# A change to a kernel

A Trainium2 kernel in raw Bass. Each change is traced through the code before it is run; then its result is given, and at the end why.

## The inputs

From the reference program:

~~~python
D_MODEL = 1024
BATCH = 1
SEQ = 512
DEPTH = 2
DEC_BATCH = 1
DEC_SEQ = 32
PAST_LEN = 512
CHUNK = 64
Q_BLOCK = 128
D_FF = 2816
N_SUB = 3
MLA_HEADS = 8
MLA_NOPE = 64
MLA_ROPE = 32
MLA_V = 64
Q_RANK = 256
KV_RANK = 128
MLA_IN = Q_RANK + KV_RANK + MLA_ROPE
RET_HEADS = 8
RET_DK = 64
RET_DV = 64
RET_IN = 2 * RET_HEADS * RET_DK + 2 * RET_HEADS * RET_DV
D_IN = MLA_IN + RET_IN
D_MIX = MLA_HEADS * MLA_V + RET_HEADS * RET_DV
ROPE_BASE = 10000.0
EPS = 1e-6
MLA_SCALE = (MLA_NOPE + MLA_ROPE) ** -0.5
RET_SCALE = RET_DK ** -0.5
NEG_INF = -1e30
kernel_name = "hybrid_mla_retention_streaming_step"
_drawn_inputs = setup_inputs
def setup_inputs(seed: int = 0) -> dict:
    key = jax.random.key(seed)
    ks = jax.random.split(key, 24)
    f32 = jnp.float32
    nrm = lambda k, shape, scale: jax.random.normal(k, shape, f32) * scale
    return {
        'x_prompt': nrm(ks[0], (BATCH, SEQ, D_MODEL), 1.0),
        'x_sample': nrm(ks[1], (DEC_BATCH, DEC_SEQ, D_MODEL), 1.0),
        'cache_kv_latent': nrm(ks[2], (DEPTH, DEC_BATCH, PAST_LEN, KV_RANK), 1.0),
        'cache_k_rope': nrm(ks[3], (DEPTH, DEC_BATCH, PAST_LEN, MLA_ROPE), 1.0),
        'state_ret': nrm(ks[4], (DEPTH, DEC_BATCH, RET_HEADS, RET_DK, RET_DV), 0.5),
        'c_prompt': nrm(ks[5], (BATCH, D_MODEL), 1.0),
        'c_sample': nrm(ks[6], (DEC_BATCH, D_MODEL), 1.0),
        'ada_w': nrm(ks[7], (DEPTH, D_MODEL, 3 * N_SUB * D_MODEL), 0.3 * D_MODEL ** -0.5),
        'ada_b': nrm(ks[8], (DEPTH, 3 * N_SUB * D_MODEL), 0.02),
        'norm_pre': 1.0 + nrm(ks[9], (DEPTH, N_SUB, D_MODEL), 0.05),
        'norm_post': 1.0 + nrm(ks[10], (DEPTH, N_SUB, D_MODEL), 0.05),
        'ffn_w1': nrm(ks[11], (DEPTH, 2, D_MODEL, D_FF), D_MODEL ** -0.5),
        'ffn_w3': nrm(ks[12], (DEPTH, 2, D_MODEL, D_FF), D_MODEL ** -0.5),
        'ffn_w2': nrm(ks[13], (DEPTH, 2, D_FF, D_MODEL), D_FF ** -0.5),
        'w_in': nrm(ks[14], (DEPTH, D_MODEL, D_IN), D_MODEL ** -0.5),
        'q_norm': 1.0 + nrm(ks[15], (DEPTH, Q_RANK), 0.05),
        'kv_norm': 1.0 + nrm(ks[16], (DEPTH, KV_RANK), 0.05),
        'w_uq': nrm(ks[17], (DEPTH, Q_RANK, MLA_HEADS * (MLA_NOPE + MLA_ROPE)), Q_RANK ** -0.5),
        'w_uk': nrm(ks[18], (DEPTH, KV_RANK, MLA_HEADS * MLA_NOPE), KV_RANK ** -0.5),
        'w_uv': nrm(ks[19], (DEPTH, KV_RANK, MLA_HEADS * MLA_V), KV_RANK ** -0.5),
        'w_out': nrm(ks[20], (DEPTH, D_MIX, D_MODEL), D_MIX ** -0.5),
    }
def setup_inputs(seed=0):
    import zlib
    import numpy as np
    out = dict(_drawn_inputs(seed))
    spreads = {}
    factors = {'cache_k_rope': 3.931, 'norm_post': 3.379, 'q_norm': 8.0}
    for name, (base, spread) in spreads.items():
        noise = np.random.default_rng([zlib.crc32(name.encode()), seed]).standard_normal(out[name].shape)
        drawn = base * np.exp(spread * noise) if base else spread * noise
        out[name] = __import__('jax').numpy.asarray(drawn.astype(out[name].dtype))
    for name, factor in factors.items():
        out[name] = (out[name] * factor).astype(out[name].dtype)
    return out
~~~

## The kernel

This version passes the check below. Parts that the changes do not touch are left out, as marked.

~~~python
from contextlib import ExitStack
import numpy as np
import concourse.bass as bass
from concourse import mybir
F32 = mybir.dt.float32
F32R = mybir.dt.float32r
BF16 = mybir.dt.bfloat16
ALU = mybir.AluOpType
ACT = mybir.ActivationFunctionType
AX = mybir.AxisListType
P = 128
D = 1024
DEPTH = 2
NP_, NS = 512, 32
T = NP_ + NS
# ... lines 16 to 22 left out
HEADS = 8
NOPE, ROPE, VD = 64, 32, 64
Q_RANK, KV_RANK = 256, 128
RDK = 64
EPS = 1e-6
MLA_SCALE = float((NOPE + ROPE) ** -0.5)
RET_SCALE = float(RDK ** -0.5)
# ... lines 30 to 43 left out
ADA_RING = 4
ADA_A = 48
ADA_B = 24
COL_A = 2 * ADA_A // ADA_RING + 8
COL_B = 2 * ADA_B // ADA_RING + 4
# ... lines 49 to 54 stand in the diff
    def at(self, layer, n):
        return layer * self.per_layer + (self.before + n)
def streaming_trunk(nc, a, o):
    ctx = ExitStack()
    with ctx:
        def sb(name, shape, dt=F32):
            return ctx.enter_context(nc.sbuf_tensor(name, shape, dt))
        def overlay(alternatives):
            made, size = {}, 0
            for group in alternatives:
                with ExitStack() as scope:
                    total = 0
# ... lines 67 to 72 stand in the diff
                            name, shape, dt = item
                            made[name] = scope.enter_context(nc.sbuf_tensor(name, shape, dt))
                            total += int(np.prod(shape[1:])) * 4
                    size = max(size, total)
            return made, size
        def signal(name, per_layer, before=0):
            return Signal(ctx.enter_context(nc.semaphore(name)), per_layer, before)
# ... lines 80 to 102 left out
        k_decay = sb("k_decay", [P, 4, 4, 2])
        k_decays = sb("k_decays", [NS, HEADS])
        cross = sb("cross", [P, 4, 2, NS])
        own_head = sb("own_head", [P, 4, NS])
        state_decay = sb("state_decay", [P, 4])
# ... lines 108 to 111 left out
        eps = sb("eps", [P, 1])
        neg_row = sb("neg_row", [P, 64])
        scratch = sb("scratch", [P, 24])
        hm, size = overlay([
            [("h_hi", [P, KD, TW], F32R), ("h_lo", [P, KD, TW], F32R)],
# ... lines 117 to 123 stand in the diff
        ])
        sb("h_space", [P, size // 4])
        h_hi, h_lo, o_ffn, ada_w = hm["h_hi"], hm["h_lo"], hm["o_ffn"], hm["ada_w"]
        decay, mla_hi, mla_lo, ret_hi, ret_lo = hm["decay"], hm["mla_hi"], hm["mla_lo"], hm["ret_hi"], hm["ret_lo"]
        um, size = overlay([
            [("u_hi", [P, FT, T], F32R), ("u_lo", [P, FT, T], F32R)],
# ... lines 130 to 137 stand in the diff
               ("prob", [P, 2, TRI], F32),
               ("o_lat", [P, 2, 512], F32), ("o_lats", [P, HEADS, NS], F32), ("cache_kv", [P, T], F32),
               ("cache_pe", [P, T], F32), ("cache_tok", [P, 4, P], F32)]]],
            [("o_mix", [P, KD, T], F32)],
        ])
        sb("u_space", [P, size // 4])
        u_hi, u_lo, kv, kpe, q_nope, q_pe = (um[n] for n in ("u_hi", "u_lo", "kv", "kpe", "q_nope", "q_pe"))
        ret_v, ret_g, kv_tok, w_ukv, ret_q, ret_k = (
# ... lines 146 to 152 stand in the diff
            um[n] for n in ("o_lats", "cache_kv", "cache_pe", "cache_tok", "o_mix"))
        ps = ctx.enter_context(nc.psum_tensor("ps", [P, 8, 512], F32))
        def pair(b):
            return ps[:, b:b + 2, 0:HT]
        def wide_pair(b):
# ... lines 158 to 163 left out
        w_used = signal("w_used", CH, 2)
# ... lines 165 to 185 left out
        z_ev = signal("z_ev", Z_C)
# ... lines 187 to 189 left out
        m_inv = signal("m_inv", 6)
        q_scaled = signal("q_scaled", 2)
# ... lines 192 to 198 left out
        uq_mm = signal("uq_mm", 6)
        gains_in = signal("gains_in", 1)
        uq_ev = signal("uq_ev", 8)
        ukv_in = signal("ukv_in", 1)
        tok_mm = signal("tok_mm", 7)
# ... lines 204 to 212 stand in the diff
        so_mm = signal("so_mm", 1)
        so_ev = signal("so_ev", 1)
        st_mm = signal("st_mm", 4)
        st_ev = signal("st_ev", 4 * 4)
        ret_prod = signal("ret_prod", 8)
        ret_high = signal("ret_high", 4)
        ret_low = signal("ret_low", 4)
        qa_mm = signal("qa_mm", HEADS)
        qa_ev = signal("qa_ev", HEADS)
        SU = 4 * HEADS + 2
# ... lines 223 to 228 left out
        pv_mm = signal("pv_mm", HEADS + 2)
        pv_ev = signal("pv_ev", HEADS + 2)
# ... lines 231 to 248 left out
        block = ctx.enter_context(nc.Block())
        @block.sync
        def _(sp):
            def load_ada(tile, slot):
                sp.dma_start(ada_w[:, slot, :], a["ada"][bass.ds(tile, 1)].rearrange("a p n -> p (a n)"))\
                    .then_inc(ada_landed[slot].sem, 16)
            def load_chunk(l, c, slot, src, width):
                sp.wait_ge(lo_done.sem, lo_done.at(l, c - 1))
                sp.dma_start(raw[:, slot, 0:width], src.rearrange("a p n -> p (a n)"))\
                    .then_inc(landed[slot].sem, 16)
            sp.dma_start(c_all[:, :, :], a["c"].partition_broadcast(P)).then_inc(c_in.sem, 16)
            for t in range(ADA_RING):
                load_ada(t, t)
            sp.dma_start(x[:, :, :], a["x"]).then_inc(x_in.sem, 16)
            consts = [(ident, "ident"), (half_ones, "half_ones"), (k_decay, "k_decay"), (k_decays, "k_decays"),
                      (cross, "cross"), (own_head, "own_head"), (state_decay, "state_decay"), (ada_b, "ada_b"), (g_pre, "g_pre"),
                      (g_post, "g_post"), (g_lat, "g_lat")]
            for t, n in consts:
                sp.dma_start(t[tuple([slice(None)] * len(t.shape))], a[n]).then_inc(const_in.sem, 16)
            for t in range(ADA_RING, 16):
                sp.wait_ge(ada_done.sem, 2 * (t - ADA_RING + 1))
                load_ada(t, t % ADA_RING)
            def ffn(l, s):
                base = FFN_C[s]
                with sp.Fori(0, UP_C // 2) as i:
# ... lines 274 to 276 left out
                def down(i, first_time=False, ada=True):
                    for k in range(4):
# ... lines 279 to 284 left out
                        for t in range(*tiles) if ada else ():
                            if not first_time or t >= ADA_RING:
                                sp.wait_ge(ada_done.sem, ada_done.at(l, 2 * first + 2 * per * i + 2 * (t - ADA_RING + 1)))
                            elif t == 0:
                                sp.wait_ge(w_used.sem, w_used.at(l, base + UP_C))
                            load_ada(l * MODS + 16 + first + i * per + t, t % ADA_RING)
                down(0, first_time=True)
                with sp.Fori(1, 4 - s) as i:
# ... lines 293 to 295 left out
            with sp.Fori(0, DEPTH) as l:
                ffn(l, 0)
                for c in range(MIX_C):
                    load_chunk(l, MIX_C0 + c, c % 2, a["w_mix"][bass.ds(l * MIX_C + c, 1)], KD * P)
                    if c == 1:
                        sp.wait_ge(w_used.sem, w_used.at(l, MIX_C0))
                        sp.dma_start(rope_tab[:, :, :], a["rope"]).then_inc(tables.sem, 16)
                        sp.dma_start(state_in[:, :, :], a["state"][bass.ds(l, 1)].rearrange("a p i v -> p (a i) v"))\
                            .then_inc(tables.sem, 16)
                    if c == Z_C + 1:
                        sp.wait_ge(w_used.sem, w_used.at(l, MIX_C0 + Z_C))
                        sp.dma_start(decay[:, :, :], a["decay"]).then_inc(decay_in.sem, 16)
                    if c == OUT_C0 + 1:
                        sp.wait_ge(kv_ready.sem, kv_ready.at(l, 1))
                        sp.dma_start(o["kv"][bass.ds(l, 1)].rearrange("a p n -> p (a n)"), kv[:, :]).then_inc(stored.sem, 16)
                        sp.wait_ge(rope.sem, rope.at(l, 3))
                        sp.dma_start(o["kpe"][bass.ds(l, 1)].rearrange("a p n -> p (a n)"), kpe[0:ROPE, :]).then_inc(stored.sem, 16)
                        sp.wait_ge(st_ev.sem, st_ev.at(l, 16))
                        sp.dma_start(o["state_p"][bass.ds(l, 1)].rearrange("a p i v -> p (a i) v"), state_p[:, :, :])\
# ... lines 315 to 321 stand in the diff
                            .then_inc(caches.sem, 16)
                        sp.dma_start(cache_tok[:, :, :], a["cache_tok"][bass.ds(l, 1)].rearrange("a p b r -> p (a b) r"))\
                            .then_inc(caches.sem, 16)
                ffn(l, 1)
            for new in x_new:
                sp.wait_ge(new.sem, new.at(DEPTH, 0))
            sp.dma_start(o["y"], x[:, :, :]).then_inc(y_out.sem, 16)
            sp.wait_ge(y_out.sem, 16)
            sp.wait_ge(stored.sem, stored.at(DEPTH, 0))
        @block.gpsimd
        def _(pool):
# ... lines 333 to 339 left out
            def add_square(l, j, m, buf):
                pool.wait_ge(out_sq.sem, out_sq.at(l, j * KD + m + 1))
                pool.wait_ge(sq_added.sem, sq_added.at(l, j * (KD - 1) + m))
                pool.tensor_tensor(squares[:, :], squares[:, :], tmp_s[:, buf, :], ALU.add).then_inc(sq_added.sem, 1)
            def add_first_squares(l, j):
                pool.wait_ge(out_sq.sem, out_sq.at(l, j * KD + 2))
                pool.tensor_tensor(squares[:, :], tmp_s[:, 0, :], tmp_s[:, 1, :], ALU.add).then_inc(sq_added.sem, 2)
            def add_odd(l, j):
                for m in range(1, KD - 1, 2):
                    pool.wait_ge(x_prod.sem, x_prod.at(l, j * 16 + 2 * m + 2))
                    pool.tensor_tensor(x[:, m, :], x[:, m, :], tmp_v[:, 1, :], ALU.add).then_inc(x_new[1].sem, 1)
# ... lines 351 to 380 left out
        def _(pe):
# ... lines 382 to 385 left out
            def tile3(bank, slot, kk, hi, lo, start, stop, half=HT):
                wh = w_hi[:, slot, kk * P:(kk + 1) * P]
                wl = w_lo[:, slot, kk * P:(kk + 1) * P]
                for t in range(2):
                    n = slice(t * half, (t + 1) * half)
                    pe.matmul(ps[:, bank + t, 0:half], wh, hi[:, n], start=start, stop=False)
                    pe.matmul(ps[:, bank + t, 0:half], wh, lo[:, n], start=False, stop=False)
                for t in range(2):
                    n = slice(t * half, (t + 1) * half)
                    last = pe.matmul(ps[:, bank + t, 0:half], wl, hi[:, n], start=False, stop=stop)
                return last
            def add_squares(src, bank, start, stop, mat):
                for t in range(2):
                    last = pe.matmul(ps[:, bank + t, 0:HT], mat[:, :], src[:, t * HT:(t + 1) * HT],
# ... lines 400 to 451 left out
            def mixer(l):
                pre_norm(l, 1)
                def z_tile(z, bank, slot, first):
# ... lines 455 to 457 left out
                    for k in range(KD):
                        if first:
                            pe.wait_ge(h_ready.sem, h_ready.at(l, H_AT[1] + 2 * k + 2))
                        last = tile3(bank, slot, k, h_hi[:, k, :], h_lo[:, k, :], k == 0, k == KD - 1)
                    last.then_inc(w_used.sem, 1)
                def norm_sum(n, buf, bank, start, stop, mat=ones):
                    pe.wait_ge(m_sq.sem, m_sq.at(l, n + 1))
                    add_squares(tmp_s[:, buf, :], bank, start, stop, mat).then_inc(m_sum.sem, 1)
# ... lines 466 to 476 left out
                for c in range(UQ_C):
                    pe.wait_ge(lo_done.sem, lo_done.at(l, MIX_C0 + Z_C + c + 1))
                    for oo in range(4):
# ... lines 480 to 484 left out
                        for k in range(2):
                            if n == 0:
                                pe.wait_ge(q_low.sem, q_low.at(l, k + 1))
                            last = tile3(2 * (n % 2), (Z_C + c) % 2, 2 * oo + k, qn_hi[:, k, :], qn_lo[:, k, :],
# ... lines 489 to 492 left out
                for b in range(5):
                    w = P if b < 4 else NS
                    bank = 4 + b % 4
                    if b == 4:
                        pe.wait_ge(tok_ev.sem, tok_ev.at(l, 1))
                    for i in range(4):
                        last = pe.transpose(ps[0:w, bank, i * P:(i + 1) * P], ret_v[:, i, b * P:b * P + w], ident[:, :])
# ... lines 500 to 508 left out
                pe.transpose(ps[0:NS, 6, 0:P], kv[:, 512:T], ident[:, :]).then_inc(tok_mm.sem, 1)
# ... lines 510 to 512 left out
                for i in range(4):
                    last = pe.transpose(ps[0:NS, 5, i * P:(i + 1) * P], ret_k[:, i, 512:T], ident[:, :])
                last.then_inc(kt_mm.sem, 1)
                for h in range(HEADS):
                    rows = slice(64 * (h % 2), 64 * (h % 2) + 64)
                    last = pe.matmul(ps[0:NS, h % 2, (h // 2) * NS:(h // 2 + 1) * NS], ret_k[rows, h // 2, 512:T],
                                     ret_q[rows, h // 2, 512:T], start=True, stop=True)
                last.then_inc(ss_mm.sem, 1)
                pe.wait_ge(tok_ev.sem, tok_ev.at(l, 7))
                pe.wait_ge(ss_mul.sem, ss_mul.at(l, 2))
                pe.wait_ge(tables.sem, tables.at(l, 32))
                for h in range(HEADS):
                    rows = slice(64 * (h % 2), 64 * (h % 2) + 64)
                    dst = ps[rows, 7, (h // 2) * NS:(h // 2 + 1) * NS]
# ... lines 527 to 539 stand in the diff
                        last = pe.transpose(ps[:, 4, b * P:(b + 1) * P], ret_k[:, i, b * P:(b + 1) * P], ident[:, :])
                    last.then_inc(kt_mm.sem, 1)
                def state_mm(i):
                    pe.wait_ge(kt_ev.sem, kt_ev.at(l, 2 + i))
                    if i:
                        pe.wait_ge(st_ev.sem, st_ev.at(l, 4 * i))
                    for b in range(4):
                        pe.matmul(ps[:, 5, 0:P], k_tok[:, b, :], v_tok[:, b, i * P:(i + 1) * P],
                                  start=b == 0, stop=b == 3)
# ... lines 549 to 579 stand in the diff
                    last.then_inc(qa_mm.sem, 1)
                    if h % 2:
                        n = h // 2
                        if n >= 2:
                            pe.wait_ge(m_root.sem, m_root.at(l, 2 + n - 1))
                        elif n == 0:
                            pe.wait_ge(st_ev.sem, st_ev.at(l, 16))
                        else:
                            pe.wait_ge(ro_ev.sem, ro_ev.at(l, 4))
                        norm_sum(3 + n, n % 2, 4 + 2 * (n % 2), True, True, half_ones)
                bank_exp = {0: 0, 1: 0, 2: 0, 3: 0}
                def scores(n):
# ... lines 592 to 595 left out
                    if kind == "p":
                        for j in range(4):
                            if n == 0:
                                pe.wait_ge(qa_ev.sem, qa_ev.at(l, HEADS))
                            if bank_exp[j]:
                                pe.wait_ge(sc_exp.sem, sc_exp.at(l, bank_exp[j]))
                            q = slice(j * P, (j + 1) * P)
# ... lines 603 to 612 left out
                    for t in range(2):
                        pe.wait_ge(sc_exp.sem, sc_exp.at(l, bank_exp[t]))
                        k = slice(t * HT, (t + 1) * HT)
# ... lines 616 to 620 left out
                def turned(n):
# ... lines 622 to 624 left out
                    for j in range(4 if kind == "p" else 1):
# ... lines 626 to 633 left out
                        if kind == "s":
                            pe.wait_ge(pv_ev.sem, pv_ev.at(l, n))
                            last = pe.transpose(ps[0:NS, 6, 0:P], prob[:, n % 2, 512:T], ident[:, :])
                        last.then_inc(at_mm.sem, 1)
                def values(n):
# ... lines 639 to 649 left out
                    else:
# ... lines 651 to 653 left out
                        last = pe.matmul(ps[:, 6, 0:P], kv_tok[0:NS, 4, :], pt[0:NS, n % 2, 512:512 + P],
                                         start=False, stop=True)
                    last.then_inc(pv_mm.sem, 1)
                def heads_out(n):
# ... lines 658 to 661 left out
                    rows = slice(64 * (h % 2), 64 * (h % 2) + 64)
# ... lines 663 to 676 left out
                for h in range(HEADS):
                    rows = slice(64 * (h % 2), 64 * (h % 2) + 64)
# ... lines 679 to 695 left out
        def _(act):
# ... lines 697 to 726 left out
            def pre_scale(l, j, next_chunk):
                act.wait_ge(columns.sem, columns.at(l, COL_A if j else 0))
                for v in range(2):
                    c = 3 * j * KD
                    nc.scalar.copy(h_hi[:, :, T + 2 * v:T + 2 * v + 2],
                                   mods[:, v, c:c + KD].unsqueeze(2).to_broadcast([P, KD, 2])).then_inc(h_high.sem, 1)
# ... lines 733 to 784 left out
            def mixer(l):
                pre_norm(l, 1, MIX_C0)
                def z_out(z, bank, dst, func=ACT.Copy):
                    act.wait_ge(w_used.sem, w_used.at(l, MIX_C0 + z + 1))
                    nc.scalar.activation(dst, pair(bank), func).then_inc(z_ev.sem, 1)
                def square(n, buf, src):
                    nc.scalar.activation(tmp_s[:, buf, :], src, ACT.Square).then_inc(m_sq.sem, 1)
                early = [zq[:, 0, :], zq[:, 1, :], kv[:, :], kpe[:, :], kpe_swap[:, :]]
                for z in range(Z_EARLY):
# ... lines 794 to 803 left out
                    if z == 4:
# ... lines 805 to 807 left out
                        for k in range(2):
                            act.wait_ge(q_scaled.sem, q_scaled.at(l, k + 1))
                            nc.scalar.copy(qn_hi[:, k, :], tmp_v[:, k, :]).then_inc(q_high.sem, 1)
                for first, tensors in ((Z_EARLY, (ret_q, ret_k)), (Z_EARLY + 8, (ret_v, ret_g))):
# ... lines 812 to 822 left out
                uq_dst = [q_nope[:, n, :] for n in range(4)] + [q_pe[:, n, :] for n in range(2)] + \
                         [q_pe_swap[:, n, :] for n in range(2)]
# ... lines 825 to 836 left out
                for n in range(7):
                    act.wait_ge(tok_mm.sem, tok_mm.at(l, n + 1))
                    if n < 5:
                        w = P if n < 4 else NS
                        nc.scalar.copy(v_tok[0:w, n, :], ps[0:w, 4 + n % 4, :])\
                            .then_inc(tok_ev.sem, 1)
                    elif n == 5:
                        nc.scalar.copy(kv_tok[:, 0:4, :].rearrange("p a n -> p (a n)"), ps[:, 5, :]).then_inc(tok_ev.sem, 1)
                    else:
                        nc.scalar.copy(kv_tok[0:NS, 4, :], ps[0:NS, 6, 0:P]).then_inc(tok_ev.sem, 1)
                high(l, MIX_C0 + OUT_C0 + 1, 1, KD * P)
                act.wait_ge(so_mm.sem, so_mm.at(l, 1))
# ... lines 849 to 855 stand in the diff
                    act.wait_ge(m_sum.sem, m_sum.at(l, 3 + n - 1))
                    square(3 + n, n % 2, ret_v[:, n, :])
                def norm_root(n):
                    act.wait_ge(m_sum.sem, m_sum.at(l, 3 + n + 1))
                    nc.scalar.activation(halves(ret_root[:, n, :]), pair(4 + 2 * (n % 2)), ACT.Sqrt,
                                         bias=eps[:, 0:1], scale=1.0 / VD).then_inc(m_root.sem, 1)
                act.wait_ge(so_ev.sem, so_ev.at(l, 1))
                norm_square(0)
                norm_square(1)
                for h in range(HEADS):
                    act.wait_ge(qa_mm.sem, qa_mm.at(l, h + 1))
                    nc.scalar.copy(q_abss[:, h, :], ps[:, 2 * (h % 2) + 1, 0:NS])
# ... lines 868 to 872 left out
                def exponential(n, j):
# ... lines 874 to 883 left out
                    c = slice(4 * (n % 2) + j, 4 * (n % 2) + j + 1)
                    nc.scalar.activation(dst, src, ACT.Exp, bias=neg_max[:, c], scale=MLA_SCALE,
                                         accum_out=exp_sum[:, c]).then_inc(sc_exp.sem, 1)
                def turned(n, j):
# ... lines 888 to 895 left out
                    else:
                        nc.scalar.copy(pt[0:NS, n % 2, 512:512 + P], ps[0:NS, 6, 0:P])
# ... lines 898 to 913 left out
                nc.scalar.copy(mla_hi[:, :, 512:T], ps[:, 6, 0:4 * NS].rearrange("p (a n) -> p a n", a=4))\
# ... lines 915 to 931 left out
        def _(dve):
# ... lines 933 to 943 left out
            def ada_group(l, land_n, n0, done0, cols, before_group=0, first_ffn=False):
                for t in range(ADA_RING):
# ... lines 946 to 955 left out
                    for v in range(2):
# ... lines 957 to 961 left out
                        v_.tensor_tensor_reduce(junk[v], ada_w[:, t, :], c_all[:, v, :], 1.0, 0.0, ALU.mult,
                                                ALU.add, acc[:, v, t:t + 1]).then_inc(ada_done.sem, 1)
# ... lines 964 to 973 left out
            def pre_columns(l, j, layer_of):
                for v in range(2):
                    c = (3 * j + 1) * KD
                    v_.scalar_tensor_tensor(out=mul_pre[:, j, v, :], in0=mods[:, v, c:c + KD], scalar=1.0,
                                            in1=g_pre[:, bass.ds(layer_of * 3 * KD + j * KD, KD)],
                                            op0=ALU.add, op1=ALU.mult).then_inc(columns.sem, 1)
            def post_columns(l, j):
                for v in range(2):
                    c = (3 * j + 2) * KD
                    v_.scalar_tensor_tensor(out=mul_post[:, j, v, :], in0=mods[:, v, c:c + KD],
                                            scalar=1.0 if j == 1 else 0.5,
                                            in1=g_post[:, bass.ds(l * 3 * KD + j * KD, KD)],
                                            op0=ALU.mult, op1=ALU.mult).then_inc(columns.sem, 1)
# ... lines 987 to 990 left out
            def pre_norm(l, j):
# ... lines 992 to 1000 left out
                for m in range(KD):
                    if m >= 2:
                        dve.wait_ge(h_ready.sem, h_ready.at(l, H_AT[j] + 2 * m - 2))
                    for v, n in enumerate(GROUPS):
                        v_.scalar_tensor_tensor(out=tmp_v[:, m % 2, n], in0=x[:, m, n], scalar=mul_pre[:, j, v, m:m + 1],
                                                in1=rinv[:, n], op0=ALU.mult, op1=ALU.mult).then_inc(h_scaled.sem, 1)
# ... lines 1007 to 1026 left out
            def post_norm(l, j, o_buf):
                invert(l, rooted, inverted, 2 * j + 1)
                dve.wait_ge(columns.sem, columns.at(l, COL_A + (COL_B if j == 2 else 0)))
                def add(m):
                    dve.wait_ge(x_prod.sem, x_prod.at(l, j * 16 + 2 * m + 2))
                    v_.tensor_tensor(x[:, m, :], x[:, m, :], tmp_v[:, m % 2, :], ALU.add).then_inc(x_new[m % 2].sem, 1)
                for m in range(KD):
                    if m >= 2:
                        dve.wait_ge(x_new[m % 2].sem, x_new[m % 2].at(l, j * (KD // 2) + m // 2))
                    for v, n in enumerate(GROUPS):
                        v_.scalar_tensor_tensor(out=tmp_v[:, m % 2, n], in0=o_buf[:, m, n], scalar=mul_post[:, j, v, m:m + 1],
                                                in1=rinv[:, n], op0=ALU.mult, op1=ALU.mult).then_inc(x_prod.sem, 1)
# ... lines 1039 to 1041 left out
            def ffn(l, s):
                pre_scale(l, 2 * s)
                with dve.Fori(0, FT // 2) as i:
                    for f in range(2):
# ... lines 1046 to 1057 left out
                        for v, at in enumerate(GROUPS):
                            v_.scalar_tensor_tensor(out=wide_v[:, f, at], in0=wide_v[:, f, at],
                                                    scalar=wide_v[:, f, T + 2 * v:T + 2 * v + 1], in1=wide_s[:, f, at],
                                                    op0=ALU.add, op1=ALU.mult).then_inc(up_mul.sem, 1)
# ... lines 1062 to 1084 left out
            def mixer(l):
# ... lines 1086 to 1089 left out
                for k in range(2):
                    v_.scalar_tensor_tensor(out=tmp_v[:, k, :], in0=zq[:, k, :], scalar=gains[:, k:k + 1], in1=rinv[:, :],
                                            op0=ALU.mult, op1=ALU.mult).then_inc(q_scaled.sem, 1)
                dve.wait_ge(q_scaled.sem, q_scaled.at(l, 2))
                invert(l, m_root, m_inv, 1)
                v_.scalar_tensor_tensor(out=kv[:, :], in0=kv[:, :], scalar=gains[:, 2:3], in1=rinv[:, :],
                                        op0=ALU.mult, op1=ALU.mult).then_inc(kv_ready.sem, 1)
                for k in range(2):
                    dve.wait_ge(q_high.sem, q_high.at(l, k + 1))
                    v_.tensor_tensor(qn_lo[:, k, :], tmp_v[:, k, :], qn_hi[:, k, :].bitcast(F32), ALU.subtract)\
# ... lines 1100 to 1106 left out
                def rotate(t, swapped):
                    turn(tmp_v[:, 0, :], t, rope_tab[:, 2, :], ALU.mult)
                    turn(tmp_v[:, 1, :], swapped, rope_tab[:, 3, :], ALU.mult)
                    turned_so_far()
                    turn(t, tmp_v[:, 0, :], tmp_v[:, 1, :], ALU.add)
# ... lines 1112 to 1114 left out
                rotate(kpe[:, :], kpe_swap[:, :])
                for g in range(2):
                    dve.wait_ge(z_ev.sem, z_ev.at(l, Z_EARLY + 4 * g + 4))
                    for t in (ret_q, ret_k):
                        a1, a2 = t[:, 2 * g, :], t[:, 2 * g + 1, :]
                        cos, sin = rope_tab[:, 0, :], rope_tab[:, 1, :]
                        dve.wait_ge(rope.sem, rope.at(l, turns[0]))
                        turn(tmp_s[:, 0, :], a1, cos, ALU.mult)
                        turn(tmp_s[:, 1, :], a2, sin, ALU.mult)
                        turn(tmp_v[:, 0, :], a1, sin, ALU.mult)
                        turn(tmp_v[:, 1, :], a2, cos, ALU.mult)
                        dve.wait_ge(rope.sem, rope.at(l, turns[0]))
                        for hh in range(4):
                            r = slice(32 * hh, 32 * hh + 32)
                            pair_tile, row = 2 * g + hh // 2, 64 * (hh % 2)
                            turn(t[row:row + 32, pair_tile, :], tmp_s[r, 0, :], tmp_s[r, 1, :], ALU.subtract)
                            turn(t[row + 32:row + 64, pair_tile, :], tmp_v[r, 1, :], tmp_v[r, 0, :], ALU.add)
                dve.wait_ge(uq_ev.sem, uq_ev.at(l, 8))
                for g in range(2):
                    turned_so_far()
                    rotate(q_pe[:, g, :], q_pe_swap[:, g, :])
                v_.tensor_tensor(q_cross[:, :, :, :], ret_q[:, :, 512:T].unsqueeze(2).to_broadcast([P, 4, 2, NS]),
                                 cross[:, :, :, :], ALU.mult).then_inc(ss_mul.sem, 1)
                dve.wait_ge(kt_mm.sem, kt_mm.at(l, 1))
                v_.tensor_tensor(k_toks[:, :, :].rearrange("p g (h d) -> p (g h) d", h=2),
                                 ps[0:NS, 5, :].rearrange("p (g d) -> p g d", g=HEADS),
                                 k_decays[:, :].unsqueeze(2).to_broadcast([NS, HEADS, RDK]), ALU.mult)\
                    .then_inc(kt_ev.sem, 1)
                dve.wait_ge(ss_mm.sem, ss_mm.at(l, 1))
                dve.wait_ge(decay_in.sem, decay_in.at(l, 16))
                v_.tensor_tensor(ret_ss[:, :, :].rearrange("p (i g) n -> p g i n", g=2),
# ... lines 1146 to 1178 stand in the diff
                for g in range(2):
                    v_.tensor_tensor(q_pes[:, g, :, :], q_pe[:, g, 512:T].unsqueeze(1).to_broadcast([P, 4, NS]),
                                     own_head[:, :, :], ALU.mult).then_inc(cache_new.sem, 1)
                def ret_prods(n):
                    dve.wait_ge(m_root.sem, m_root.at(l, 2 + n + 1))
# ... lines 1184 to 1187 left out
                    v_.tensor_tensor(ret_v[:, n, :], ret_v[:, n, :], rinv[:, :], ALU.mult).then_inc(ret_prod.sem, 1)
                    dve.wait_ge(ret_prod.sem, ret_prod.at(l, 2 * n + 1))
                    v_.tensor_tensor(ret_v[:, n, :], ret_v[:, n, :], ret_g[:, n, :], ALU.mult).then_inc(ret_prod.sem, 1)
# ... lines 1191 to 1195 left out
                for g in range(4):
                    v_.tensor_scalar(own_keys[g][:, 0:NP_], kpe[:, 0:NP_], own_head[:, g, 0:1], None, ALU.mult)\
                        .then_inc(own_in.sem, 1)
                def maximum(n, j):
                    kind, h = ITEMS[n]
                    u = FIRST_UNIT[n] + j
                    c = slice(4 * (n % 2) + j, 4 * (n % 2) + j + 1)
# ... lines 1203 to 1208 left out
                    v_.tensor_scalar(neg_max[:, c], row_max[:, c], -MLA_SCALE, None, ALU.mult).then_inc(sc_max.sem, 1)
                def normal(u):
# ... lines 1211 to 1213 left out
                    c = slice(4 * (n % 2) + j, 4 * (n % 2) + j + 1)
# ... lines 1215 to 1217 left out
                    v_.tensor_scalar(prob[:, n % 2, at:at + w], prob[:, n % 2, at:at + w], inv_sum[:, c], None, ALU.mult)\
# ... lines 1219 to 1250 left out
                v_.tensor_tensor(mla_lo[:, :, 512:T], ps[:, 6, 0:4 * NS].rearrange("p (a n) -> p a n", a=4),
# ... lines 1252 to 1268 left out
def tables():
# ... lines 1270 to 1280 left out
    decay = np.where(diff >= 0, np.exp(np.maximum(diff, 0) * log_g[None, :, None]), 0.0) * RET_SCALE
    head = np.arange(HEADS).reshape(4, 2)
    tok = (np.arange(4)[None, :] * P + p[:, None])
    k_decay = np.exp((511 - tok)[:, None, :, None] * log_g[head][None, :, None, :]) * RET_SCALE
# ... lines 1285 to 1290 left out
    state_decay = np.exp(NS * log_g[of_row])
# ... lines 1292 to 1366 left out
~~~

## The check

Each version is built for the chip and then run in the instruction-level simulator with its race detector on. The run must end, and the outputs must be finite and agree with the reference within bounds. A version can fail by a data race, a semaphore race, a deadlock, NaN or inf, wrong values, a read of memory that it has not written, or a refusal by the build. The simulator fills memory that was never written with NaN and refuses most reads of bytes that still belong to an earlier tile.

## Change 1, to the kernel above

~~~diff
--- before.py
+++ after.py
@@ -49,6 +49,7 @@
 N_CONST = 11
 TRI = 10 * P
 TRI_AT = [P * j * (j + 1) // 2 for j in range(4)]
+ST_AT = [0, 512, 896, 1152]
 class Signal:
     def __init__(self, sem, per_layer, before=0):
         self.sem, self.per_layer, self.before = sem, per_layer, before
@@ -67,6 +68,8 @@
                     for item in group:
                         if isinstance(item, list):
                             inner, more = overlay(item)
+                            room = "room_" + next(iter(inner))
+                            scope.enter_context(nc.sbuf_tensor(room, [P, more // 4], F32))
                             made.update(inner)
                             total += more
                         else:
@@ -117,7 +120,7 @@
             [("ada_w", [P, ADA_RING, D], F32), ("ada_end", [P, KD * TW - ADA_RING * D], F32),
              ("o_ffn", [P, KD, T], F32)],
             [("decay", [P, HEADS, 512], F32), ("q_cross", [P, 4, 2, NS], F32), ("ret_ss", [NS, HEADS, NS], F32),
-             ("k_toks", [NS, 4, P], F32), ("k_tok", [P, 4, P], F32), ("ret_st", [P, 4, 512], F32)],
+             ("k_toks", [NS, 4, P], F32), ("k_tok", [P, 4, P], F32), ("ret_st0", [P, 2, TRI], F32)],
             [("ret_root", [P, 4, T], F32)],
             [("mla_hi", [P, 4, T], F32R), ("mla_lo", [P, 4, T], F32R),
              ("ret_hi", [P, 4, T], F32R), ("ret_lo", [P, 4, T], F32R)],
@@ -130,8 +133,9 @@
             [("kv", [P, T], F32), ("kpe", [P, T], F32), ("q_nope", [P, 4, T], F32), ("q_pe", [P, 2, T], F32),
              ("ret_v", [P, 4, T], F32), ("ret_g", [P, 4, T], F32), ("kv_tok", [P, 5, P], F32),
              ("w_ukv", [P, 8, P], F32), ("state_in", [P, 4, VD], F32), ("state_p", [P, 4, VD], F32),
-             [[("ret_q", [P, 4, T], F32), ("ret_k", [P, 4, T], F32), ("kpe_swap", [P, T], F32),
-               ("q_pe_swap", [P, 2, T], F32), ("rope_tab", [P, 4, T], F32),
+             [[("ret_q", [P, 4, T], F32), ("ret_k", [P, 4, T], F32),
+               [[("kpe_swap", [P, T], F32), ("q_pe_swap", [P, 2, T], F32), ("rope_tab", [P, 4, T], F32)],
+                [("ret_st1", [P, 2, TRI], F32)]],
                [[("zq", [P, 2, T], F32), ("qn_hi", [P, 2, T], F32R), ("qn_lo", [P, 2, T], F32R)],
                 [("v_tok", [P, 5, 512], F32)]]],
               [("q_abs", [P, HEADS, 512], F32), ("q_abss", [P, HEADS, NS], F32), ("q_pes", [P, 2, 4, NS], F32), ("pt", [P, 2, TRI], F32),
@@ -146,7 +150,8 @@
             um[n] for n in ("ret_v", "ret_g", "kv_tok", "w_ukv", "ret_q", "ret_k"))
         kpe_swap, q_pe_swap, rope_tab, v_tok, state_in, zq = (
             um[n] for n in ("kpe_swap", "q_pe_swap", "rope_tab", "v_tok", "state_in", "zq"))
-        qn_hi, qn_lo, state_p, k_tok, ret_st = um["qn_hi"], um["qn_lo"], um["state_p"], hm["k_tok"], hm["ret_st"]
+        qn_hi, qn_lo, state_p, k_tok = um["qn_hi"], um["qn_lo"], um["state_p"], hm["k_tok"]
+        ret_st = [hm["ret_st0"], um["ret_st1"]]
         ret_root, q_cross, ret_ss, k_toks = hm["ret_root"], hm["q_cross"], hm["ret_ss"], hm["k_toks"]
         q_abs, q_abss, q_pes, pt, prob, o_lat = (um[n] for n in ("q_abs", "q_abss", "q_pes", "pt", "prob", "o_lat"))
         o_lats, cache_kv, cache_pe, cache_tok, o_mix = (
@@ -204,9 +209,9 @@
         tok_ev = signal("tok_ev", 7)
         kt_mm = signal("kt_mm", 5)
         kt_ev = signal("kt_ev", 5)
-        rs_mm = signal("rs_mm", 4 * HEADS)
-        rs_mul = signal("rs_mul", 4 * HEADS)
-        ro_mm = signal("ro_mm", HEADS)
+        rs_mm = signal("rs_mm", 16)
+        rs_mul = signal("rs_mul", 16)
+        ro_mm = signal("ro_mm", 4)
         ro_ev = signal("ro_ev", 4)
         ss_mm = signal("ss_mm", 1)
         ss_mul = signal("ss_mul", 2)
@@ -315,7 +320,7 @@
                             .then_inc(stored.sem, 16)
                         sp.dma_start(o["state_s"][bass.ds(l, 1)].rearrange("a p i v -> p (a i) v"), state_in[:, :, :])\
                             .then_inc(stored.sem, 16)
-                        sp.wait_ge(ro_mm.sem, ro_mm.at(l, HEADS))
+                        sp.wait_ge(ro_mm.sem, ro_mm.at(l, 4))
                         sp.dma_start(cache_kv[:, 0:PAST], a["cache_kv"][bass.ds(l, 1)].rearrange("a p n -> p (a n)"))\
                             .then_inc(caches.sem, 16)
                         sp.dma_start(cache_pe[:, 0:PAST], a["cache_pe"][bass.ds(l, 1)].rearrange("a p n -> p (a n)"))\
@@ -527,13 +532,30 @@
                     pe.matmul(dst, v_tok[0:NS, 4, h * VD:(h + 1) * VD], ret_ss[:, h, :], start=True, stop=False)
                     last = pe.matmul(dst, state_in[:, h // 2, :], q_cross[:, h // 2, h % 2, :], start=False, stop=True)
                 last.then_inc(so_mm.sem, 1)
-                def ret_scores(h):
-                    rows = slice(64 * (h % 2), 64 * (h % 2) + 64)
-                    for b in range(4):
-                        if h:
-                            pe.wait_ge(rs_mul.sem, rs_mul.at(l, 4 * (h - 1) + b + 1))
-                        pe.matmul(ps[:, b, 0:512 - b * P], ret_k[rows, h // 2, b * P:(b + 1) * P],
-                                  ret_q[rows, h // 2, b * P:512], start=True, stop=True).then_inc(rs_mm.sem, 1)
+                def ret_scores(n):
+                    i, b = n // 4, n % 4
+                    if n >= 2:
+                        pe.wait_ge(rs_mul.sem, rs_mul.at(l, n - 1))
+                    for hh in range(2):
+                        rows = slice(64 * hh, 64 * hh + 64)
+                        last = pe.matmul(ps[:, 2 * (b % 2) + hh, 0:512 - b * P], ret_k[rows, i, b * P:(b + 1) * P],
+                                         ret_q[rows, i, b * P:512], start=True, stop=True)
+                    last.then_inc(rs_mm.sem, 1)
+                def ret_values(n):
+                    i, b = n // 4, n % 4
+                    if b == 0:
+                        if i == 1:
+                            pe.wait_ge(so_ev.sem, so_ev.at(l, 1))
+                        if i >= 2:
+                            pe.wait_ge(ro_ev.sem, ro_ev.at(l, i - 1))
+                    pe.wait_ge(rs_mul.sem, rs_mul.at(l, n + 1))
+                    w = 512 - b * P
+                    for hh in range(2):
+                        rows = slice(64 * hh, 64 * hh + 64)
+                        last = pe.matmul(ps[rows, 6 + i % 2, b * P:512], v_tok[:, b, i * P + 64 * hh:i * P + 64 * hh + 64],
+                                         ret_st[i % 2][:, hh, ST_AT[b]:ST_AT[b] + w], start=b == 0, stop=b == 3)
+                    if b == 3:
+                        last.then_inc(ro_mm.sem, 1)
                 def state(i):
                     pe.wait_ge(kt_ev.sem, kt_ev.at(l, 1 + i))
                     for b in range(4):
@@ -549,31 +571,22 @@
                     pe.matmul(ps[:, 5, P:2 * P], k_toks[:, i, :], v_tok[0:NS, 4, i * P:(i + 1) * P],
                               start=True, stop=True).then_inc(st_mm.sem, 1)
                 ret_scores(0)
-                for h in range(HEADS):
-                    if h < HEADS - 1:
-                        ret_scores(h + 1)
-                    if h % 2 == 0:
-                        state(h // 2)
-                    else:
-                        state_mm(h // 2)
-                    rows = slice(64 * (h % 2), 64 * (h % 2) + 64)
-                    bank = 6 + (h // 2) % 2
-                    if h == 2:
-                        pe.wait_ge(so_ev.sem, so_ev.at(l, 1))
-                    if h >= 4:
-                        pe.wait_ge(ro_ev.sem, ro_ev.at(l, h // 2 - 1))
-                    for b in range(4):
-                        pe.wait_ge(rs_mul.sem, rs_mul.at(l, 4 * h + b + 1))
-                        last = pe.matmul(ps[rows, bank, b * P:512], v_tok[:, b, h * VD:(h + 1) * VD],
-                                         ret_st[:, b, 0:512 - b * P], start=b == 0, stop=b == 3)
-                    last.then_inc(ro_mm.sem, 1)
+                ret_scores(1)
+                for n in range(16):
+                    if n < 14:
+                        ret_scores(n + 2)
+                    if n % 4 == 0:
+                        state(n // 4)
+                    if n % 4 == 2:
+                        state_mm(n // 4)
+                    ret_values(n)
                 pe.wait_ge(st_ev.sem, st_ev.at(l, 16))
                 for h in range(HEADS):
                     rows = slice(64 * (h % 2), 64 * (h % 2) + 64)
                     if h >= 2:
                         pe.wait_ge(qa_ev.sem, qa_ev.at(l, h - 1))
                     else:
-                        pe.wait_ge(rs_mul.sem, rs_mul.at(l, 32))
+                        pe.wait_ge(rs_mul.sem, rs_mul.at(l, 16))
                     for t, n in enumerate((slice(0, 512), slice(512, T))):
                         last = pe.matmul(ps[:, 2 * (h % 2) + t, 0:n.stop - n.start], w_ukv[rows, h // 2, :],
                                          q_nope[rows, h // 2, n], start=True, stop=True)
@@ -849,7 +862,7 @@
                 nc.scalar.copy(ret_v[:, :, 512:T], ps[:, 7, 0:4 * NS].rearrange("p (a n) -> p a n", a=4))\
                     .then_inc(so_ev.sem, 1)
                 for n in range(4):
-                    act.wait_ge(ro_mm.sem, ro_mm.at(l, 2 * n + 2))
+                    act.wait_ge(ro_mm.sem, ro_mm.at(l, n + 1))
                     nc.scalar.copy(ret_v[:, n, 0:512], ps[:, 6 + n % 2, :]).then_inc(ro_ev.sem, 1)
                 def norm_square(n):
                     act.wait_ge(ro_ev.sem, ro_ev.at(l, n + 1))
@@ -1146,33 +1159,35 @@
                                  ps[0:NS, 0:2, 0:4 * NS].rearrange("p g (i n) -> p g i n", i=4),
                                  decay[0:NS, :, 0:NS].rearrange("p (i g) n -> p g i n", g=2), ALU.mult)\
                     .then_inc(ss_mul.sem, 1)
-                for h in range(HEADS):
-                    if h:
-                        dve.wait_ge(ro_mm.sem, ro_mm.at(l, h))
-                    for b in range(4):
-                        dve.wait_ge(rs_mm.sem, rs_mm.at(l, 4 * h + b + 1))
-                        w = 512 - b * P
-                        v_.tensor_tensor(ret_st[:, b, 0:w], ps[:, b, 0:w], decay[:, h, 0:w], ALU.mult)\
-                            .then_inc(rs_mul.sem, 1)
-                    i = h // 2
-                    if h % 2 == 0:
-                        dve.wait_ge(kt_mm.sem, kt_mm.at(l, 2 + i))
-                        if i:
-                            dve.wait_ge(st_mm.sem, st_mm.at(l, i))
-                        v_.tensor_tensor(k_tok[:, :, :].rearrange("p b (h d) -> p b h d", h=2),
-                                         ps[:, 4, :].rearrange("p (b h d) -> p b h d", b=4, h=2),
-                                         k_decay[:, i, :, :].unsqueeze(3).to_broadcast([P, 4, 2, RDK]), ALU.mult)\
-                            .then_inc(kt_ev.sem, 1)
-                    else:
-                        dve.wait_ge(st_mm.sem, st_mm.at(l, i + 1))
-                        for hh in range(2):
-                            r = slice(64 * hh, 64 * hh + 64)
-                            v_.tensor_copy(state_p[r, i, :], ps[r, 5, hh * VD:(hh + 1) * VD]).then_inc(st_ev.sem, 1)
-                            v_.scalar_tensor_tensor(out=state_in[r, i, :], in0=state_in[r, i, :],
-                                                    scalar=state_decay[r, i:i + 1],
-                                                    in1=ps[r, 5, P + hh * VD:P + (hh + 1) * VD],
-                                                    op0=ALU.mult, op1=ALU.add).then_inc(st_ev.sem, 1)
-                dve.wait_ge(ro_mm.sem, ro_mm.at(l, HEADS))
+                def decayed(n):
+                    i, b = n // 4, n % 4
+                    if b == 0 and i >= 2:
+                        dve.wait_ge(ro_mm.sem, ro_mm.at(l, i - 1))
+                    dve.wait_ge(rs_mm.sem, rs_mm.at(l, n + 1))
+                    w = 512 - b * P
+                    v_.tensor_tensor(ret_st[i % 2][:, :, ST_AT[b]:ST_AT[b] + w], ps[:, 2 * (b % 2):2 * (b % 2) + 2, 0:w],
+                                     decay[:, 2 * i:2 * i + 2, 0:w], ALU.mult).then_inc(rs_mul.sem, 1)
+                for i in range(4):
+                    decayed(4 * i)
+                    dve.wait_ge(kt_mm.sem, kt_mm.at(l, 2 + i))
+                    if i:
+                        dve.wait_ge(st_mm.sem, st_mm.at(l, i))
+                    v_.tensor_tensor(k_tok[:, :, :].rearrange("p b (h d) -> p b h d", h=2),
+                                     ps[:, 4, :].rearrange("p (b h d) -> p b h d", b=4, h=2),
+                                     k_decay[:, i, :, :].unsqueeze(3).to_broadcast([P, 4, 2, RDK]), ALU.mult)\
+                        .then_inc(kt_ev.sem, 1)
+                    decayed(4 * i + 1)
+                    decayed(4 * i + 2)
+                    decayed(4 * i + 3)
+                    dve.wait_ge(st_mm.sem, st_mm.at(l, i + 1))
+                    for hh in range(2):
+                        r = slice(64 * hh, 64 * hh + 64)
+                        v_.tensor_copy(state_p[r, i, :], ps[r, 5, hh * VD:(hh + 1) * VD]).then_inc(st_ev.sem, 1)
+                        v_.scalar_tensor_tensor(out=state_in[r, i, :], in0=state_in[r, i, :],
+                                                scalar=state_decay[r, i:i + 1],
+                                                in1=ps[r, 5, P + hh * VD:P + (hh + 1) * VD],
+                                                op0=ALU.mult, op1=ALU.add).then_inc(st_ev.sem, 1)
+                dve.wait_ge(ro_mm.sem, ro_mm.at(l, 4))
                 v_.tensor_copy(cache_kv[:, PAST:T], kv[:, 512:T]).then_inc(cache_new.sem, 1)
                 v_.tensor_copy(cache_pe[:, PAST:T], kpe[:, 512:T]).then_inc(cache_new.sem, 1)
                 dve.wait_ge(rope.sem, rope.at(l, 57))
~~~

### Trace

1. Hunks in order.
 - `ST_AT` is added.
 - `overlay` reserves a `room_...` tensor after each nested list.
 - `ret_st` in the h overlay becomes `ret_st0` `[P, 2, TRI]`.
 - `ret_st1` is overlaid on `kpe_swap`, `q_pe_swap`, `rope_tab`.
 - `ret_st` becomes a list of two.
 - `rs_mm` and `rs_mul` go to 16 per layer, `ro_mm` to 4.
 - SP's cache load waits `ro_mm` 4.
 - PE gets paired `ret_scores(n)` on banks 0-3, `ret_values(n)` on banks 6/7, and a 16-step loop around `state` (bank 4) and `state_mm` (bank 5).
 - The q_abs loop waits `rs_mul` 16.
 - ACT waits `ro_mm` n+1.
 - DVE gets `decayed(n)` and a reordered k_tok/state sequence.

2. Does `overlay` still place everything correctly? The recursive call leaves its scopes before returning, so an item after a nested list would land on top of it. Now one follows: the zq/v_tok list comes after the kpe_swap/ret_st1 list. `scope.enter_context(nc.sbuf_tensor(room, [P, more // 4], F32))` retakes exactly that range. The names are `room_kpe_swap`, `room_zq`, `room_ret_q`, all distinct.
 Offsets from the start of ret_q: ret_q 0-8704, ret_k 8704-17408, kpe_swap 17408-19584, q_pe_swap to 23936, rope_tab to 32640. The zq list runs 32640-45696, and v_tok 32640-42880. v_tok keeps its earlier offset. ret_st1 needs 2*1280*4 = 10240 bytes, 17408-27648, less than the room of 15232. The sibling group ends at 50432 and still sets the size, so the u space does not grow.

3. h overlay: decay 16384, q_cross 1024, ret_ss 1024, k_toks 2048, k_tok 2048, so ret_st0 covers 22528-32768. The group grows from 30720 to 32768 bytes. The mla/ret group is 4*4*544*4 = 34816, already larger, so no growth.

4. Shapes. `ST_AT` 0, 512, 896, 1152 with widths 512, 384, 256, 128 ends at 1280 = TRI. The DVE output is `[P,2,w]`, in0 is two PSUM banks `[P,2,w]`, in1 is `decay[:, 2i:2i+2, 0:w]`. Only one tensor input is in PSUM, and PSUM plus SBUF cannot form the two-SBUF-input quadrant hang. Each matmul writes at most 512 fp32 in one bank. Head 2i+hh matches v_tok columns i*128+64*hh and decay rows 2i+hh. The values agree with the removed code.

5. Can two PE row tiles write one bank together? `ret_scores` uses rows 0-63 for hh=0 and 64-127 for hh=1. The PSUM page of the Trainium skill warns that different row tiles may not hit one bank at once. The bank is `2 * (b % 2) + hh`: n=0 gives banks 0,1; n=1 gives 2,3; n=2 gives 0,1 after `rs_mul` 1. Each half has its own bank and reuse follows a DVE read. In the q_abs loop, head 0 uses banks 0,1 and head 1 uses 2,3, after `rs_mul` 16. No overlap.

6. First use of banks 0-3. Banks 0,1 held the ss scores, and PE has already waited `ss_mul` 2, which follows the DVE read. Banks 2,3 held uq tiles; DVE waits `uq_ev` 8 before its ss_mul increments, so that same PE wait covers their evacuation for n=1.

7. Accumulation in banks 6/7. For i=0 both halves now interleave: b=0 starts rows 0-63, then rows 64-127; b=1..3 add. Does the second start clear the first group's bits? The zero region is the bank times the quadrants written, so hh=1 clears quadrants 2,3 only. b=0 sets all 512 columns and later blocks add onto b*128:512. The interleaved `state` and `state_mm` writes sit in banks 4 and 5. Intact.

8. Reuse of banks 6/7. i=0: bank 6 was drained before `tok_ev` 7. i=1: bank 7 waits `so_ev` 1. i=2 waits `ro_ev` 1, the copy of bank 6; i=3 waits `ro_ev` 2, the copy of bank 7. ACT waits `ro_mm` n+1, incremented on the last matmul at b==3; matmuls complete in program order, so hh=0 is covered too.

9. PE and DVE by hand.
 - PE: scores 0,1; at n=0 scores 2 (rs_mul 1), state(0) (kt_ev 1), values 0 (rs_mul 1); n=1 scores 3 (2), values 1 (2); n=2 scores 4 (3), state_mm(0) (kt_ev 2), values 2 (3); n=3 scores 5 (4), values 3, ro_mm 1.
 - DVE: decayed 0, then kt_mm 2, which needs only rs_mul 1; kt_ev 2; decayed 1, 2, 3 need rs_mm 2, 3, 4, the last needing rs_mul 2; then st_mm 1, behind scores 4, which needs rs_mul 3. All reachable.
 - Middle, i=1: decayed 4 has rs_mm 5. kt_mm 3 lies behind scores 6, needing rs_mul 5, just given. st_mm 2 lies behind scores 8, needing rs_mul 7, given by decayed 6. decayed 8 waits ro_mm 1, given at n=3.
 - Last, i=3: decayed 12 waits ro_mm 2, from values 7, needing rs_mul 8. That half needs so_ev, given by ACT after so_mm, issued before the loop. scores 15 is issued at n=13 on rs_mul 14. state_mm(3) at n=14 needs kt_ev 5, following decayed 12, and st_ev 12. DVE then gets st_mm 4, and st_ev reaches 16.
 No cycle appears. Increment totals are 16, 16 and 4, matching the constants.

10. Reuse of the ret_st buffers. decayed 8 overwrites ret_st[0] after ro_mm 1, meaning values 0-3 finished. decayed 12 overwrites ret_st[1] after ro_mm 2. decayed 4 needs no such wait, since it is the first write to ret_st[1] in the layer. Values n waits rs_mul n+1, so each read sees its own block.

11. What did ret_st[1] overwrite? kpe_swap is last read by the products in `rotate(kpe..., kpe_swap...)`, q_pe_swap and rope_tab by those in `rotate(q_pe..., q_pe_swap...)`. `turned_so_far()` stands between those products and the final add, all on DVE before decayed 4. Their writers were also awaited: uq_ev 8 for q_pe_swap, z_ev for kpe_swap; the rope_tab wait is in lines left out, but the table is read before this point. Next layer's rope load waits for a full FFN's weights.

12. What later overwrites ret_st1? q_pes at 17408-18432 and pt at 18432-28672. q_pes is written by DVE after `ro_mm` 4, so values 15 is complete. pt comes after the score phase. q_abs and q_abss end at 17408, just below it. The SP cache loads begin at 44032, above v_tok, and wait ro_mm 4.

13. ret_st0's extra bytes 30720-32768 lie over h_lo, whose readers are z tiles earlier on PE, and over ret_lo, written after the later norms. ret_root 0-8704 lies on decay: PE's norm_sum follows st_ev 16, and that follows decayed 15. Clear.

14. k_tok and banks 4/5: DVE rewrites k_tok for i after st_mm i; state(i) waits kt_ev 1+i before rewriting bank 4; state_mm(i) waits st_ev 4i before bank 5. The order moved but each wait stayed.

15. Weighing. No fault was found. The riskiest new access is decayed(4) writing ret_st1 over the rope tables, closed by `turned_so_far()` before the last rotation add; next is the alternating reuse, closed by `dve.wait_ge(ro_mm.sem, ro_mm.at(l, i - 1))`. What remains is a left-out line using an old ro_mm or rs_mul count, which the printed lines do not show. The forecast is that the version passes.

Verdict before the run: it passes the check (chance of passing: 90 in 100).

### Result

The version passed the check. It also gave the right result on a Trainium2 chip.

## Why change 1 passed

A near version failed with a data race:

~~~text
RaceCondition: Single-core race (core 0)
WRITE(kpe_swap) without proper synchronization with prior op READ(zq) which is DVE instruction #507, but this WRITE is only synchronized with DVE instructions through #504.
[cut]
~~~

From that version to this one:

~~~diff
--- before.py
+++ after.py
@@ -69,4 +69,6 @@
                         if isinstance(item, list):
                             inner, more = overlay(item)
+                            room = "room_" + next(iter(inner))
+                            scope.enter_context(nc.sbuf_tensor(room, [P, more // 4], F32))
                             made.update(inner)
                             total += more
~~~

`overlay` closes a nested list's scopes before it returns, so without a reservation the next item of the group starts at the nested list's own offset. This change is the first to put an item after a nested list: the `zq`/`v_tok` list now follows the `kpe_swap`/`ret_st1` list. In the earlier form a nested list always stood last in its group, which protected it.

`scope.enter_context(nc.sbuf_tensor(room, [P, more // 4], F32))` retakes the range. It holds 2176 + 4352 + 8704 = 15232 bytes from offset 17408, so `zq` starts at 32640.

The near version lacks exactly the two `room` lines. There `zq` also starts at 17408, and `zq[:, 0, :]` has the same 2176 bytes as `kpe_swap`. The message names that alias: WRITE(`kpe_swap`) against READ(`zq`) by DVE #507, with synchronization only through #504. The write is likely the fifth early projection, since `early` lists `kpe_swap[:, :]` fifth and `z_out` writes it on the Scalar engine. The read is likely DVE's `in0=zq[:, k, :]`. No wait is meant to order them, because the two tensors are meant to be disjoint.

The deciding rule, that a closed scope's bytes are handed out again, comes from the code and the message. The near version on a chip: not run.

The trace in hindsight. The forecast was right. Step 2 decided it: it saw that the following list "would land on top" without the room and closed that with the `room` line; its offsets 17408, 32640, 45696 and its 15232 bytes recount correctly. Step 15 ranked `decayed(4)` over the rope tables as the riskiest access, while the near version broke at the layout. Step 11 rested on left-out lines for the `rope_tab` wait and for the body of `turned_so_far()`; the `z_ev` waits printed in the `for g in range(2)` loop already cover the write of `kpe_swap` before `decayed(4)`. The pass settles for the simulator the doubt about old `ro_mm` or `rs_mul` counts in left-out lines; the chip run adds a right result.

To carry over. When a change puts an item after a nested group in a scoped overlay allocator, check that the nested group's full size stays reserved after its scopes close, and add up the offset at which the next tensor starts.
